# A change to a kernel

A Trainium2 kernel in Tile. Each change is traced through the code before it is run; then its result is given, and at the end why.

## The inputs

From the reference program:

~~~python
D_MODEL = 1024
BATCH = 1
SEQ = 1024
DEPTH = 1
PLE_DIM = 256
MIX_WIDTH = D_MODEL
ATTN_WIDTH = MIX_WIDTH // 2
SGU_WIDTH = MIX_WIDTH - ATTN_WIDTH
HEAD_DIM = 64
N_ATTN_HEADS = ATTN_WIDTH // HEAD_DIM
N_SGU_GROUPS = 4
SGU_GROUP_DIM = SGU_WIDTH // N_SGU_GROUPS
SGU_CHUNK = 128
DILATION_PAIRS = ((128, 1), (512, 4), (2048, 16))
QBLK = 128
D_FF = ((8 * D_MODEL + 3 * 256 - 1) // (3 * 256)) * 256
PROJ_COLS = 3 * ATTN_WIDTH + 2 * SGU_WIDTH
EPS = 1e-6
NEG = -1e30
kernel_name = "hybrid_dilated_attn_gmlp_block"
_drawn_inputs = setup_inputs
def setup_inputs(seed: int = 0) -> dict:
    key = jax.random.key(seed)
    ks = jax.random.split(key, 20)
    f32 = jnp.float32
    def nrm(k, shape, scale):
        return jax.random.normal(k, shape, f32) * scale
    def gain(k, shape):
        return 1.0 + 0.05 * jax.random.normal(k, shape, f32)
    L = DEPTH
    return {
        "x": jax.random.normal(ks[0], (BATCH, SEQ, D_MODEL), f32),
        "p": jax.random.normal(ks[1], (DEPTH, BATCH, SEQ, PLE_DIM), f32),
        "ln_pre_mix": gain(ks[2], (L, D_MODEL)),
        "w_in": nrm(ks[3], (L, D_MODEL, PROJ_COLS), D_MODEL ** -0.5),
        "sgu_ln_g": gain(ks[4], (L, SGU_GROUP_DIM)),
        "sgu_ln_b": nrm(ks[5], (L, SGU_GROUP_DIM), 0.02),
        "w_spatial": nrm(ks[6], (L, N_SGU_GROUPS, SGU_CHUNK, SGU_CHUNK), SGU_CHUNK ** -0.5),
        "b_spatial": gain(ks[7], (L, N_SGU_GROUPS, SGU_CHUNK)),
        "attn_out_norm": gain(ks[8], (L, ATTN_WIDTH)),
        "sgu_out_norm": gain(ks[9], (L, SGU_WIDTH)),
        "w_out": nrm(ks[10], (L, MIX_WIDTH, D_MODEL), MIX_WIDTH ** -0.5),
        "ln_post_mix": gain(ks[11], (L, D_MODEL)),
        "ln_pre_ffn": gain(ks[12], (L, D_MODEL)),
        "w_gate_up": nrm(ks[13], (L, D_MODEL, 2 * D_FF), D_MODEL ** -0.5),
        "w_down": nrm(ks[14], (L, D_FF, D_MODEL), D_FF ** -0.5),
        "ln_post_ffn": gain(ks[15], (L, D_MODEL)),
        "w_pe_gate": nrm(ks[16], (L, D_MODEL, D_MODEL), D_MODEL ** -0.5),
        "b_pe_gate": nrm(ks[17], (L, D_MODEL), 0.02),
        "w_pe_proj": nrm(ks[18], (L, PLE_DIM, D_MODEL), PLE_DIM ** -0.5),
    }
def setup_inputs(seed=0):
    import zlib
    import numpy as np
    out = dict(_drawn_inputs(seed))
    spreads = {}
    factors = {'sgu_ln_g': 15.116, 'sgu_ln_b': 30.38, 'b_pe_gate': 29.152, 'b_spatial': 4.555}
    for name, (base, spread) in spreads.items():
        noise = np.random.default_rng([zlib.crc32(name.encode()), seed]).standard_normal(out[name].shape)
        drawn = base * np.exp(spread * noise) if base else spread * noise
        out[name] = __import__('jax').numpy.asarray(drawn.astype(out[name].dtype))
    for name, factor in factors.items():
        out[name] = (out[name] * factor).astype(out[name].dtype)
    return out
~~~

## The kernel

This version passes the check below. Parts that the changes do not touch are left out, as marked.

~~~python
import bisect
import heapq
from contextlib import ExitStack
import numpy as np
import concourse.bass as bass
import concourse.tile as tile
from concourse import mybir
from concourse._compat import with_exitstack
F32 = mybir.dt.float32
F32R = mybir.dt.float32r
AF = mybir.ActivationFunctionType
ALU = mybir.AluOpType
PSUM = bass.MemoryType.PSUM
P = 128
S = 1024
D = 1024
NT = S // P
KT = D // P
H = 8
HD = 64
AW = 512
# ... lines 22 to 24 left out
PLE = 256
# ... lines 26 to 28 left out
LO, HI = slice(0, 512), slice(512, 1024)
ADD, SUB, MUL = ALU.add, ALU.subtract, ALU.mult
class Buf:
    def __init__(self, kind, shape, dt, name, group):
        self.kind, self.shape, self.dt, self.name, self.group = kind, shape, dt, name, group
        n = int(np.prod(shape[1:]))
        self.unit = n if kind == "P" else max(1, n // 64)
        self.idx = np.arange(n).reshape(shape[1:])
        self.seen, self.real, self.left, self.born, self.last, self.slot = [], None, 0, None, None, None
        self.until, self.ahead = 0.0, 0
class Ref:
    def __init__(self, buf, path, idx, parts, dt):
        self.buf, self.path, self.idx, self.parts, self.dt = buf, path, idx, parts, dt
    def __getitem__(self, key):
        key = key if isinstance(key, tuple) else (key,)
        a, b, _ = key[0].indices(self.parts[1] - self.parts[0])
        parts = (self.parts[0] + a, self.parts[0] + b)
        return Ref(self.buf, self.path + (lambda v: v[key],), self.idx[key[1:]], parts, self.dt)
    def then(self, f, idx=None, dt=None):
        return Ref(self.buf, self.path + (f,), self.idx if idx is None else idx, self.parts, dt or self.dt)
    def f32(self):
        return self.then(lambda v: v.bitcast(F32), dt=F32)
    def split(self, n):
        idx = self.idx.reshape(-1, n)
        return self.then(lambda v: v.rearrange("p (k n) -> p k n", n=n), idx)
    def flat(self):
        return self.then(lambda v: v.rearrange("p a b -> p (a b)"), self.idx.reshape(-1))
# ... lines 56 to 83 left out
class Graph:
    CAP = {"M": 47, "S": 14, "T": 28, "P": 8}
# ... lines 86 to 90 left out
        self.ops, self.all, self.uid, self.limits, self.rank = [], [], 0, {}, 0
# ... lines 92 to 95 left out
    def call(self, engine, what, *args, after=(), **kw):
        o = Op()
        o.i, o.what, o.args, o.kw = len(self.ops), what, args, kw
        o.engines = (engine,) if isinstance(engine, str) else engine
        refs = [v for v in args if isinstance(v, Ref)]
        outs = [kw[k] for k in ("out", "accum_out") if isinstance(kw.get(k), Ref)]
        if "out" not in kw and refs and isinstance(args[0], Ref):
            outs.insert(0, refs.pop(0))
        ins = refs + [v for k, v in kw.items() if isinstance(v, Ref) and k not in ("out", "accum_out")]
        return self.add(o, outs, ins, after)
    def add(self, o, outs, ins, after):
        deps = {id(x): x for x in after}
        o.new = []
        for v in ins + outs:
            m, q = v.mask()
            writes = v.psum or any(v is w for w in outs)
            kept = []
            for x, xm, xq, xw in v.buf.seen:
                if (writes or xw) and xm & m and xq & q:
                    deps[id(x)] = x
                    if writes and not xm & ~m and not xq & ~q and x is not o:
                        continue
                kept.append((x, xm, xq, xw))
            kept.append((o, m, q, writes))
            if v.buf.born is None:
                assert writes, f"{v.buf.name} is read before it is written"
                v.buf.born = o.i
                self.all.append(v.buf)
                if v.buf.kind in self.CAP:
                    o.new.append(v.buf)
            v.buf.seen, v.buf.last = kept, o.i
        deps.pop(id(o), None)
        o.deps = list(deps.values())
        o.users, o.rank = [], self.rank + o.i
        o.bufs = list({id(v.buf): v.buf for v in ins + outs if v.buf.kind in self.CAP}.values())
        for b in o.bufs:
            b.left += 1
        self.price(o, outs, ins)
        self.ops.append(o)
        return o
    def price(self, o, outs, ins):
        o.cost, o.port, o.table, o.bytes, o.sure = {}, {}, None, 0, 0.0
        n = max([v.n for v in outs[:1] + ins[:1]])
        for e in o.engines:
            port = False
            if e == "tensor":
                n = ins[1].n
                if o.what == "transpose":
                    busy, done = 0.110, 0.27
                elif ins[0].dt == F32R:
                    busy = max(0.110, (n + 32) / 2400.0)
                    done = n / 2400.0 + 0.18
                else:
                    busy = 0.222 if n <= P else n * 4 / 2400.0
                    done = busy + 0.16
            elif e == "vector":
# ... lines 152 to 157 left out
                done = busy
                busy -= 0.06
                port = n > 16 and not any(v.psum for v in tensors) and bool(tensors)
            elif e == "scalar":
                done = n / 1200.0 + (0.16 if ins[0].psum else 0.19)
                busy = done - 0.08
                if isinstance(o.kw.get("bias"), Ref):
                    done, busy = done + 0.093, busy + 0.093
                if "accum_out" in o.kw:
                    done, busy = done + 0.1, busy + 0.09
                o.table = TABLES.get(next((a for a in o.args if isinstance(a, AF)), None))
            elif e == "gpsimd":
# ... lines 170 to 173 left out
                done, port = busy, n > 16
            else:
                size = [v for v in outs + ins if isinstance(v, Ref) and v.buf.kind in "MSTC"][0]
                o.bytes = size.n * 4 * (size.parts[1] - size.parts[0])
                busy, done = 0.45, 0.0
            o.cost[e], o.port[e] = (busy, done), port
    def order(self):
        ops = self.ops
        n = len(ops)
        for o in ops:
            o.waits = len(o.deps)
            for d in o.deps:
                d.users.append(o)
        live = {k: np.zeros(n + 1, int) for k in self.CAP}
        for o in ops:
            for b in o.new:
                live[b.kind][o.i : b.last + 1] += 1
        for k, v in live.items():
            if v.max() > self.CAP[k]:
                raise ValueError(f"{k}: {v.max()} tiles at {int(v.argmax())}, {ops[int(v.argmax())].what}")
        early = {k: np.zeros(n + 1, int) for k in self.CAP}
        free = {k: [(0.0, s) for s in range(c)] for k, c in self.CAP.items()}
        group = {}
        engines = ("tensor", "vector", "scalar", "gpsimd", "sync")
        at = dict.fromkeys(engines, 0.0)
        port, dma, table, lanes = 0.0, 1.5, 0, [0.0] * 8
        waiting = {e: [] for e in engines}
        coming, events = [], [0.0]
        done, first = [False] * n, 0
        def release(o):
            ready = {}
            for e in o.engines:
                ready[e] = max([d.end + (LATENCY[e] if d.engine != e else 0.0) for d in o.deps], default=0.0)
                if e in ("tensor", "vector") and o.deps:
                    own = [d for d in o.deps if d.engine == e]
                    other = [d.end + LATENCY[e] for d in o.deps if d.engine != e]
                    ready[e] = max(other + [d.start + d.cost[e][0] for d in own], default=0.0)
                    o.sure = max(other, default=-1.0) + self.MARGIN
                heapq.heappush(coming, (ready[e], o.rank, o.i, e))
# ... lines 213 to 216 left out
        def fits(o, now):
            new = [b for b in o.bufs if b.slot is None]
            if o.i > first + self.WINDOW and new:
                return False
            for b in new:
                if not free[b.kind] or free[b.kind][0][0] > now:
                    return False
                if b.group in self.limits and group.get(b.group, 0) >= self.limits[b.group]:
                    if first < o.i:
                        return False
            for kind in {b.kind for b in new}:
                born = [b.born for b in new if b.kind == kind]
                if first < max(born):
                    used = live[kind][first : max(born)] + early[kind][first : max(born)]
# ... lines 231 to 233 left out
        def pick(e, now):
            best = None
            front = ops[first]
            for rank, i in waiting[e][: self.LOOK[e]] + [(front.rank, first)] * ((front.rank, first) in waiting[e]):
                o = ops[i]
# ... lines 239 to 248 left out
        for o in ops:
# ... lines 250 to 253 left out
        while left:
            if not events:
                raise ValueError(f"stuck at {ops[first].what} {first}")
# ... lines 257 to 259 left out
            while coming and coming[0][0] <= now + 1e-9:
                _, rank, i, e = heapq.heappop(coming)
                if ops[i].start is not None:
                    continue
                bisect.insort(waiting[e], (rank, i))
            for e in engines:
                if at[e] > now + 1e-9 or not waiting[e]:
                    continue
                o = pick(e, now)
                if o is None:
                    continue
                busy, took = o.cost[e]
                o.start, o.engine = now, e
                if o.table and o.table != table:
                    busy, took, table = busy + 1.4, took + 1.4, o.table
                at[e] = now + busy
                if e == "sync":
                    dma = max(dma, now + 0.4) + o.bytes / 330e3
                    o.end = dma + 1.7
                    lanes = lanes[1:] + [o.end]
                    at[e] = max(at[e], lanes[0])
                else:
                    o.end = now + took
# ... lines 283 to 289 left out
                for b in o.new:
                    b.slot = heapq.heappop(free[b.kind])[1]
                    group[b.group] = group.get(b.group, 0) + 1
                    b.ahead = first
                    early[b.kind][first : b.born] += 1
                for b in o.bufs:
                    b.left -= 1
                    b.until = max(b.until, o.end)
                    if not b.left:
                        heapq.heappush(free[b.kind], (b.until, b.slot))
                        group[b.group] -= 1
                        live[b.kind][b.born : b.last + 1] -= 1
                        early[b.kind][b.ahead : b.born] -= 1
                        heapq.heappush(events, b.until)
                done[o.i] = True
                left -= 1
                while first < n and done[first]:
                    first += 1
                for u in o.users:
                    u.waits -= 1
                    if not u.waits:
                        release(u)
                heapq.heappush(events, at[e])
                heapq.heappush(events, now + 0.02)
        return sorted(ops, key=lambda o: (o.start, o.i))
    def issue(self, tc, ctx):
        nc = tc.nc
        pools = {}
        for k in self.CAP:
            space = {"space": PSUM} if k == "P" else {}
            pools[k] = ctx.enter_context(tc.tile_pool(name=f"pool_{k.lower()}", bufs=1, **space))
        fixed = ctx.enter_context(tc.tile_pool(name="fixed", bufs=1))
        for b in self.all:
            if b.kind == "C":
                b.real = fixed.tile(b.shape, b.dt, name=b.name)
            elif b.kind == "D":
                b.real = tc.dram_tile(b.shape, b.dt, name=b.name)
        for o in self.order():
# ... lines 328 to 334 left out
def hybrid_block(ctx: ExitStack, tc, a, out):
    G = Graph()
    def M(dt=F32, shape=(P, 1024), group=None):
        return G.buf("M", shape, dt, group)
    def SM(dt=F32, shape=(P, 512), group=None):
        return G.buf("S", shape, dt, group)
    def PB(shape=(P, 512), group=None):
        return G.buf("P", shape, F32, group)
    def T1(n=1):
        return G.buf("T", (P, 8))[:, :n]
    def C(shape):
        return G.buf("C", shape)
    def DR(shape):
        return G.buf("D", shape)
    def pe(what, *args, **kw):
        return G.call("tensor", what, *args, **kw)
    def dve(what, **kw):
        return G.call("vector", what, **kw)
    def load(dst, src, rate=1.0):
        o = G.call("sync", "dma_start", dst, src)
        o.bytes /= rate
        return o
    def tt(dst, x, y, op=ADD, engines="vector"):
        return G.call(engines, "tensor_tensor", out=dst, in0=x, in1=y, op=op)
    def copy(dst, src):
        return G.call("scalar", "copy", dst, src)
    def act(dst, src, f, **kw):
        return G.call("scalar", "activation", dst, src, f, **kw)
    def split(hi, lo, x, engines="vector"):
        copy(hi, x)
        tt(lo, x, hi.f32(), SUB, engines)
# ... lines 366 to 377 left out
    def load_raw(piece, group="raw"):
        n, parts = piece
        raws = []
        for part in parts:
            raw = M(group=group)
# ... lines 383 to 390 left out
    def split_raw(raws, n, engines="vector", gains=None):
        got = []
        for raw in raws:
# ... lines 394 to 406 left out
    ident, mhalf = C([P, P]), C([P, 8])
# ... lines 408 to 419 left out
    def norm_apply(dst, x, rstd, g):
        dve("scalar_tensor_tensor", out=dst, in0=x, scalar=rstd, in1=g, op0=MUL, op1=MUL)
    def transposed(src, n, group=None):
        ps = PB((P, n, P), group)
        for j in range(n):
            pe("transpose", ps[:, j, :], src[:, j * P : (j + 1) * P], ident)
        return ps
    def mm3(ps, l, r, first, last, **kw):
        pe("matmul", ps, l[0], r[0], start=first, stop=False, **kw)
        pe("matmul", ps, l[0], r[1], start=False, stop=False, **kw)
        pe("matmul", ps, l[1], r[0], start=False, stop=last, **kw)
    def gemm(ps, terms):
        for i, (l, r) in enumerate(terms):
            mm3(ps, l, r, i == 0, i == len(terms) - 1)
        return ps
    def run(gen):
        for _ in gen:
            pass
    class Feat:
        def __init__(self):
            self.t, self.half = {}, {}
        def put(self, key, t, src):
            if key not in self.t:
                self.t[key] = [tuple(M(F32R, (P, 2, 512)) for _ in range(2)) for _ in range(2)]
            c = slice((t % 4) * P, (t % 4 + 1) * P)
            for i in range(2):
                copy(self.t[key][i][0][:, :, c], src[:, 2 * i : 2 * i + 2, :])
            for i in range(2):
                hi, lo = self.t[key][i]
                tt(lo[:, :, c], src[:, 2 * i : 2 * i + 2, :], hi[:, :, c].f32(), SUB)
        def tok(self, key, t, k):
            c = slice((t % 4) * P, (t % 4 + 1) * P)
            return tuple(x[:, k % 2, c] for x in self.t[key][k // 2])
        def wide(self, key, k):
            return tuple(x[:, k % 2, :] for x in self.t[key][k // 2])
        def first(self, t, halves):
            if t % 2 == 0:
                self.half[t] = [M(F32, (P, 2, 512)) for _ in range(2)]
            for j, v in enumerate(halves):
# ... lines 459 to 477 stand in the diff
            tt(b(0, 0), b(0, 1), b(0, 0))
        if q == 5:
            tt(tmp, b(1, 1), b(0, 0), SUB)
            tt(b(1, 0), b(1, 0), b(0, 0), SUB)
        return tmp if q == 5 else b(*{1: (0, 0), 2: (1, 0), 3: (1, 1), 4: (1, 0), 6: (0, 0), 7: (0, 1)}[q])
    ORDER = (1, 2, 6, 5, 7, 3, 4)
    x = a["x"][0]
    g_raw, g_pre = M()[:1, :], M()
    ones = SM()[:1, :P]
    G.call("vector", "memset", ones, 1.0)
    load(g_raw, a["ln_pre_mix"])
    xts = {}
    def x_load(t):
        xts[t] = M()
        load(xts[t], x[t * P : (t + 1) * P, :])
    x_load(0)
    load(ident, a["c_ident"])
# ... lines 495 to 498 left out
    wv_raw.append(load_raw(piece_a(w_in, 1024, 1), None))
    for t in range(4, 6):
        x_load(t)
    for cs in (LO, HI):
        ps = PB()
        pe("matmul", ps, ones, g_raw[:, cs], start=True, stop=True)
        G.call("vector", "tensor_copy", g_pre[:, cs], ps)
    A = Feat()
    def x_chain(t):
        xt, xn = xts.pop(t), [SM(), SM()]
# ... lines 509 to 515 stand in the diff
        load(vd[t * P : (t + 1) * P], v)
    vd, sgud = DR([S, AW]), DR([S, AW])
    ppd, h1d = DR([S, D]), DR([S, D])
    sd = {q: DR([NG * P, 512]) for q in range(1, 8)}
    x_chain(0)
    wv1 = split_raw(wv_raw[0], 512, EITHER)
    x_chain(1)
    wv2 = split_raw(wv_raw[1], 512, EITHER)
# ... lines 524 to 529 left out
    for r1, r2 in zip(*wv_raw):
        for cs in (LO, HI):
            tt(r2[:, cs], r2[:, cs], r1[:, cs], SUB, EITHER)
    wvd = split_raw(wv_raw[1], 512, EITHER)
    for t in range(4, NT):
# ... lines 535 to 538 left out
    def spatial_weights():
        wsp, crow, causal = SM(F32, (P, 4, P)), SM()[:12, :P], SM()[:, :P]
        load(causal, a["c_causal"])
        bcast(lng, a["sgu_ln_g"][0])
        bcast(lnb, a["sgu_ln_b"][0])
        for i, v in enumerate((a["b_spatial"][0], a["attn_out_norm"].rearrange("o (k p) -> (o k) p", p=P),
                               a["sgu_out_norm"].rearrange("o (k p) -> (o k) p", p=P))):
            load(crow[4 * i : 4 * i + 4], v)
        load(wsp, a["w_spatial"][0].rearrange("g i j -> i g j"))
        ps = PB((P, 4, P))
        for g in range(4):
            pe("transpose", ps[:, g, :], wsp[:, g, :], ident)
        tt(wmT, ps, causal.over(4), MUL)
        pb = PB()[:, :12]
        pe("transpose", pb, crow, ident[:12, :12])
        G.call("vector", "tensor_copy", cols, pb)
    spatial_weights()
    def z_norm(z):
# ... lines 557 to 561 left out
        rs = rstd_from(mv[:, :, 1], 4, 1.0)
# ... lines 563 to 567 left out
    def mix(t, z, u):
        ps = PB((P, 4, P))
# ... lines 570 to 574 left out
        load(sgud[t * P : (t + 1) * P], u)
    def in_products(c0, c1, mm):
        raws = {}
        for q in ORDER:
            for j, c in {1: ((0, 0),), 2: ((1, 0),), 6: ((0, 1), (1, 1))}.get(q, ()):
                raws[j, c] = load_raw(piece_a(w_in, (c0, c1)[c], j))
            if q in (1, 2, 5):
                got = [PB() for _ in range(4)]
                if q == 1:
                    one = got
                else:
                    two = got
            banks = two if q in (2, 5, 3) else one
            for k in range(4):
                tmp = SM() if q == 5 else None
                w = winograd_b(q, lambda j, c: raws[j, c][k // 2][:, k % 2 * 512 : k % 2 * 512 + 512], tmp)
                hl = M(F32R, (P, 2, 512), "whl")
                split(hl[:, 0], hl[:, 1], w)
                for i in range(4):
                    mm(q, banks[i], i, k, q in (1, 2, 5) and k == 0, k == 3, hl)
            yield q, banks
    zs, us = {}, {}
    def zu_mm(q, ps, i, k, first, last, hl):
        mm3(ps, A.tok(q, i, k), (hl[:, 0], hl[:, 1]), first, last, skip_group_check=True)
    def gelu(v, src):
        AFTER["gelu"] = act(v, src, AF.Gelu_apprx_tanh)
    for q, banks in in_products(2048, 1536, zu_mm):
        for i in range(4):
            if q in (1, 6, 5):
                v, t = {1: (zs, i), 6: (us, i), 5: (us, i + 4)}[q]
                v[t] = SM()
                copy(v[t], banks[i])
            elif q == 4:
                zs[i + 4] = SM()
                gelu(zs[i + 4], banks[i])
            else:
                v = {2: zs, 3: us}.get(q, us)[i + 4 * (q == 7)]
                tt(v, banks[i], v)
                gelu(v, v)
            if q in (2, 4):
                z_norm(zs[i + 4 * (q == 4)].split(P))
# ... lines 616 to 652 stand in the diff
    def softmax(ps, e, bias, nmax, dsum):
        dve("tensor_tensor_reduce", out=e, in0=ps, in1=bias, scale=-1.0, scalar=3.0e38, op0=ADD, op1=ALU.min,
            accum_out=nmax)
        AFTER["exp"] = act(e, e, AF.Exp, bias=nmax, scale=-1.0, accum_out=dsum, after=[AFTER["gelu"]])
# ... lines 657 to 670 stand in the diff
                nmax, dsum = T1(), den[:, h, i : i + 1]
            else:
                c = 4 * hh + i - 4
                nmax, dsum = (v[:, c : c + 1] for v in stats[pr][:2])
            softmax(ps, e[:, at : at + n], bias[:, 512:768] if i == 4 else bias[:, 512 - n : 512], nmax, dsum)
            for j in range(j0, i + 1):
                blocks.setdefault(j, {})[ii] = e[:, at + (j - j0) * P : at + (j - j0 + 1) * P]
            at += n
        po = PB(group="av")[:, :256]
        order = sorted(blocks, key=lambda j: (len(blocks[j]) < 2, j))
        for b in range(0, len(order), 3 if Pq == 2 else 2):
            ps = PB((P, 4, P), "turn")
            places, n = [], 0
            for j in order[b : b + (3 if Pq == 2 else 2)]:
                for ii in sorted(blocks[j]):
                    pe("transpose", ps[:, n + ii - min(blocks[j]), :], blocks[j][ii], ident)
                places.append((j, min(blocks[j]), n, len(blocks[j])))
                n += len(blocks[j])
            eh, el = SM(F32R, (P, 4, P)), SM(F32R, (P, 4, P))
# ... lines 690 to 696 stand in the diff
        if Pq not in att:
# ... lines 698 to 719 stand in the diff
        ps = PB((P, 4, P), "turn")
        for c in range(4):
            pe("transpose", ps[:, c, :], e[:, c, :], ident)
        eh, el = SM(F32R, (P, 4, P)), SM(F32R, (P, 4, P))
        split(eh.flat(), el.flat(), ps.flat())
        po = PB((P, 4, P), "av")
        for c in range(4):
# ... lines 727 to 734 stand in the diff
            load(std[pr][x * S : (x + 1) * S].then(lambda u: u.rearrange("(h s c) -> s h c", h=2, c=4)),
                 v.then(lambda u: u.rearrange("p (h c) -> p h c", c=4)))
        rows16 = SM()[:16, :P]
        load(rows16, std[pr][: 2 * S].then(lambda u: u.rearrange("(r p) -> r p", p=P)))
        ps = PB(group="turn")[:, :16]
        pe("transpose", ps, rows16, ident[:16, :16])
        nm2, d2, nm, w1, w2 = (T1(8) for _ in range(5))
        G.call("vector", "tensor_copy", nm2, ps[:, :8])
        G.call("vector", "tensor_copy", d2, ps[:, 8:])
        tt(nm, nm1, nm2, ALU.min)
        for w, v, d in ((w1, nm1, d1), (w2, nm2, d2)):
            tt(w, nm, v, SUB)
            AFTER["exp"] = act(w, w, AF.Exp, after=[AFTER["gelu"]])
            tt(d, d, w, MUL)
        tt(d1, d1, d2)
        dve("reciprocal", out=d1, in_=d1)
        o2 = far.pop(pr)
        for w in (w1, w2):
            tt(w, w, d1, MUL)
        heads = lambda v: v.then(lambda u: u.rearrange("p t (h d) -> p t h d", d=HD))
        for k in range(2):
            wide = lambda w, k=k: w.then(lambda u: u.rearrange("p (h t) -> p t h", t=4)[:, 2 * k : 2 * k + 2, :]
                                         .unsqueeze(3).to_broadcast([P, 2, 2, HD]))
            o1, of = heads(att[2 + k][:, :, pr * P : (pr + 1) * P]), heads(o2[:, 2 * k : 2 * k + 2, :])
            tt(o1, o1, wide(w1), MUL)
            tt(of, of, wide(w2), MUL)
            tt(o1, o1, of)
    gain = {}
    def group_chain(v, junk):
        rstd = rstd_from(sumsq(v, junk), 1, AW)
        hl = M(F32R, (P, 2, 4, P))
        split(hl[:, 0], hl[:, 1], transposed(v, 4))
        return rstd, hl
    def half_terms(hl, wp):
        return [((hl[:, 0, k], hl[:, 1, k]), wp[k]) for k in range(4)]
    ws, wa, part = [], [], {}
    def gated(t):
        if t == 0:
            ws.extend(weights(piece_a(w_out, nh * 512, 1), sgu_gain) for nh in range(2))
        v = SM()
        load(v, sgud[t * P : (t + 1) * P])
        part[t] = M()
        rstd, hl = group_chain(v, part[t][:, LO])
        for nh, cs in enumerate((LO, HI)):
            act(part[t][:, cs], gemm(PB(group="fill"), half_terms(hl, ws[nh])), AF.Copy, scale=rstd)
            yield 12
    p, wpp = a["p"][0][0], []
    def ple(t):
        if t == 0:
            wpp.extend(weights(piece_r(w_pp, 0)))
        pt = SM()[:, :PLE]
        load(pt, p[t * P : (t + 1) * P, :])
        ps = PB((P, 2, P), "fill")
        for k in range(2):
            pe("transpose", ps[:, k, :], pt[:, k * P : (k + 1) * P], ident)
        pair = SM(F32R, (P, 2, PLE))
        split(pair[:, 0], pair[:, 1], ps.flat())
        for cs in (LO, HI):
            ps = gemm(PB(group="fill"), [
                (tuple(pair[:, i, k * P : (k + 1) * P] for i in range(2)), tuple(v[:, cs] for v in wpp[k]))
                for k in range(2)
            ])
            pp = SM()
            copy(pp, ps)
            load(ppd[t * P : (t + 1) * P, cs], pp)
            yield 7
    F, kept = Feat(), {}
    def attn_out(t):
        if t == 0:
            wa.extend(weights(piece_a(w_out, nh * 512, 0), attn_gain) for nh in range(2))
            for n, src in (("post", "ln_post_mix"), ("ffn", "ln_pre_ffn")):
                gain[n] = M()
                bcast(gain[n], a[src][0])
        rstd, hl = group_chain(att[t // 2][:, t % 2], SM())
        for nh, cs in enumerate((LO, HI)):
            ps = gemm(PB(), half_terms(hl, wa[nh]))
            dve("scalar_tensor_tensor", out=part[t][:, cs], in0=ps, scalar=rstd, in1=part[t][:, cs], op0=MUL, op1=ADD)
    def h_chain(t):
        xt, f, m = M(), M(), part[t]
        load(xt, x[t * P : (t + 1) * P, :])
        norm_apply(m, m, rstd_from(sumsq(m, f), 1, D), gain["post"])
        tt(m, m, xt, ADD, EITHER)
# ... lines 817 to 823 stand in the diff
    def block(n, q):
        tmp = SM(F32, (P, 4, P)) if q == 5 else None
        return winograd_b(q, lambda j, c: raws[n][j].split(2 * P)[:, :, c * P : (c + 1) * P], tmp)
    def product(n, q, s, ps, first):
        hl = M(F32R, (P, 2, 4, P), "whl")
        split(hl[:, 0], hl[:, 1], s)
# ... lines 830 to 853 stand in the diff
            copy(u, one)
            product(n, 2, block(n, 2), two, True)
            tt(gate0, two, u)
        act(gate0, gate0, AF.Silu, after=[AFTER["exp"]])
        def read(dst, ps):
            if p1 is None:
                copy(dst, ps)
            else:
                tt(dst, ps, p1)
        product(n, 6, block(n, 6), one, p1 is not None)
        read(u, one)
        three, up1, gate1 = PB(), SM(), SM()
        product(n, 5, block(n, 5), three, True)
        read(up1, three)
        product(n, 7, block(n, 7), one, False)
        tt(up1, one, up1)
        product(n, 3, block(n, 3), three, False)
        tt(u, three, u)
        tt(gate0, gate0, u, MUL)
        product(n, 4, block(n, 4), one, False)
        if p1 is not None:
            tt(gate1, one, p1)
        AFTER["silu"] = act(gate1, one if p1 is None else gate1, AF.Silu)
        tt(gate1, gate1, up1, MUL)
        g = slice((n // 2) * P, (n // 2 + 1) * P)
        if n % 2 == 0:
            y_even[:] = gate0, gate1
            load(sd[1][g], gate0)
        else:
            (e0, e1), (y0, y1) = y_even, (gate0, gate1)
            load(sd[2][g], y0)
            load(sd[4][g], y1)
            s1, s2, s4 = SM(), SM(), SM()
            for q, dst, v, w, op in ((5, s1, e1, y1, ADD), (7, e1, e0, e1, SUB), (6, s2, s1, e0, SUB),
                                     (3, s4, y0, s2, SUB)):
                tt(dst, v, w, op)
                load(sd[q][g], dst)
    def chain(*gens):
        for g in gens:
            yield from g
    def feed(fill, n):
        while n > 0:
            got = next(fill, None)
# ... lines 897 to 928 stand in the diff
    others = chain(*(ple(t) for t in range(NT)), *(gated(t) for t in range(NT)))
    def rows_out(*ts):
# ... lines 931 to 948 stand in the diff
        gate_up(n)
    acc, w_raw = [M() for _ in range(NT)], {}
    USED = {1: ((0, 0),), 2: ((1, 0),), 6: ((0, 1), (1, 1))}
    one = [PB() for _ in range(4)]
    for q in ORDER:
        if q in (2, 5):
            two = [PB() for _ in range(4)]
        banks = two if q in (2, 5, 3) else one
        for g in range(NG):
            for j, c in USED.get(q, ()):
                cs = slice(c * 512, (c + 1) * 512)
                if (g, j) not in w_raw:
                    w_raw[g, j] = M()
                load(w_raw[g, j][:, cs], w_dn[(2 * g + j) * P : (2 * g + j + 1) * P, cs])
            tmp = SM() if q == 5 else None
            s = winograd_b(q, lambda j, c: w_raw[g, j][:, c * 512 : (c + 1) * 512], tmp)
            if g % 2 == 0:
                n = min(2, NG - g)
                r = M(F32, (P, 2, 512), "raw")
                load(r[:, :n], sd[q][g * P : (g + n) * P].then(lambda v: v.rearrange("(g p) c -> p g c", p=P)))
            sv, tv = M(F32R, (P, 2, 512), "whl"), M(F32R, (P, 2, 512), "whl")
            split(sv[:, 0], sv[:, 1], r[:, g % 2])
            split(tv[:, 0], tv[:, 1], s)
# ... lines 972 to 974 left out
        for i in range(4):
            low, high = acc[i], acc[4 + i]
            dst = {1: low[:, LO], 2: low[:, LO], 6: low[:, HI], 3: low[:, HI],
                   5: high[:, HI], 7: high[:, HI], 4: high[:, LO]}[q]
            if q in (1, 6, 5, 4):
                copy(dst, banks[i])
            else:
                tt(dst, banks[i], dst)
    g_pf, b_pe = M(), M()
# ... lines 984 to 986 left out
    def ffn_out(t):
        y, h1, pp = acc[t], M(), M()
# ... lines 989 to 997 left out
    def embed(t, nh, n, h2, hT, pp):
        for c in range(0, 512, n):
            cs = slice(nh * 512 + c, nh * 512 + c + n)
# ... lines 1001 to 1015 left out
    G.limits = {"raw": 8, "whl": 10, "wsum": 3, "fill": 2, "score": 3, "av": 2, "turn": 2}
    with tc.manual_schedule():
        G.issue(tc, ctx)
def shape_constants():
    row = np.arange(P)[:, None]
    slopes = 2.0 ** -(np.arange(H) + 1.0)
    def bias(dist, keep=True):
# ... lines 1023 to 1027 left out
    far = 4 * P + 4 * (row - np.arange(P)[None, :])
# ... lines 1029 to 1053 left out
~~~

## The check

Each version is built for the chip and then run in the instruction-level simulator with its race detector on. The run must end, and the outputs must be finite and agree with the reference within bounds. A version can fail by a data race, a semaphore race, a deadlock, NaN or inf, wrong values, a read of memory that it has not written, or a refusal by the build. The simulator fills memory that was never written with NaN and refuses most reads of bytes that still belong to an earlier tile. Tile gives a tile its slot at its first write; tiles of one tag take their slots in the order in which the code first writes them, while other ready work may be reordered; a deadlock over slots is found when the kernel is built. The race detector takes semaphore waits and drains, with what follows from them, as order. Queue order serves between TensorE's matmuls and transposes, except in the row-tile case below; on another engine it does not order a compute instruction's write after an earlier compute instruction's read, whatever the distance. It also counts as data races, when nothing orders them, two engines on one PSUM bank and 32-partition quadrant, reads included; two matmuls from different row tiles of one tiling mode into one bank and quadrant; and two Pool instructions in which different Q7 cores both read or both write the same 16 partitions, the cores being counted from each operand's start partition. A wait on an engine's compute instruction covers its earlier compute instructions. Most reads of SBUF or PSUM bytes last written under another tensor's name are refused, padding included.

## Change 1, to the kernel above

~~~diff
--- before.py
+++ after.py
@@ -459,19 +459,19 @@
                 ps = transposed(v, 4)
                 copy(self.half[t // 2 * 2][j][:, t % 2], ps.flat())
                 self.put(1 + j, t, ps)
-        def second(self, t, halves):
+        def second(self, t, halves, order=(6, 5, 7, 3, 4)):
             x1, x2 = (v[:, t % 2].split(P) for v in self.half[(t - 4) // 2 * 2])
-            x3, s1, s2, s3, s4 = (SM(F32, (P, 4, P)) for _ in range(5))
-            ps = transposed(halves[0], 4)
-            copy(x3, ps)
-            tt(s3, x1, ps, SUB)
+            x3, s1, s2 = (SM(F32, (P, 4, P)) for _ in range(3))
+            copy(x3, transposed(halves[0], 4))
             ps = transposed(halves[1], 4)
-            self.put(4, t, ps)
             tt(s1, ps, x3)
             tt(s2, s1, x1, SUB)
-            tt(s4, x2, s2, SUB)
-            for q, v in ((5, s1), (6, s2), (3, s4), (7, s3)):
-                self.put(q, t, v)
+            for q in order:
+                if q == 7:
+                    tt(x3, x1, x3, SUB)
+                if q == 3:
+                    tt(s2, x2, s2, SUB)
+                self.put(q, t, {6: s2, 5: s1, 7: x3, 3: s2, 4: ps}[q])
     def winograd_b(q, b, tmp):
         if q == 6:
             tt(b(0, 1), b(1, 1), b(0, 1), SUB)
@@ -509,7 +509,7 @@
         rstd = rstd_from(sumsq(xt, M()), 1, D)
         for v, cs in zip(xn, (LO, HI)):
             norm_apply(v, xt[:, cs], rstd, g_pre[:, cs])
-        (A.first if t < 4 else A.second)(t, xn)
+        (A.first if t < 4 else A.second)(t, xn, *([(4, 5, 6, 3, 7)] if t >= 4 else []))
     def v_out(t, terms):
         v = SM()
         copy(v, gemm(PB(), [(A.tok(q, t, k), w[k]) for q, w in terms for k in range(4)]))
@@ -616,37 +616,55 @@
             if q in (3, 4):
                 t = i + 4 * (q == 4)
                 mix(t, zs.pop(t).split(P), us.pop(t))
-    qf, kf = [M() for _ in range(4)], [M() for _ in range(4)]
+    qk_low, qk_high = [M(F32, (P, 2, 512)) for _ in range(4)], [M(F32, (P, 2, 512)) for _ in range(4)]
+    qd, kd = DR([AW, 512]), DR([AW, S])
     def qk_mm(q, ps, i, k, first, last, hl):
         cs = slice(i * P, (i + 1) * P)
         mm3(ps, (hl[:, 0, cs], hl[:, 1, cs]), A.wide(q, k), first, last, skip_group_check=True)
     for q, banks in in_products(0, AW, qk_mm):
         for i in range(4):
-            dst = {1: qf[i][:, LO], 2: qf[i][:, LO], 6: kf[i][:, LO], 3: kf[i][:, LO],
-                   5: kf[i][:, HI], 7: kf[i][:, HI], 4: qf[i][:, HI]}[q]
+            low, high, rs = qk_low[i], qk_high[i], slice(i * P, (i + 1) * P)
+            dst = {1: low[:, 0], 2: low[:, 0], 6: low[:, 1], 3: low[:, 1], 5: high[:, 1], 7: high[:, 1], 4: high[:, 0]}[q]
             if q in (1, 6, 5, 4):
                 copy(dst, banks[i])
             else:
                 tt(dst, banks[i], dst)
+            if q in (3, 7, 4):
+                load({3: kd[rs, LO], 7: kd[rs, HI], 4: qd[rs]}[q], dst)
     qk = {}
-    def prepare(pr):
-        (qh, ql), (kh, kl) = hl = [(M(F32R), M(F32R)) for _ in range(2)]
-        for cs in (LO, HI):
-            G.call("scalar", "mul", qh[:, cs], qf[pr][:, cs], HD**-0.5)
-            dve("scalar_tensor_tensor", out=ql[:, cs], in0=qf[pr][:, cs], scalar=HD**-0.5, in1=qh[:, cs].f32(),
-                op0=MUL, op1=SUB)
-            split(kh[:, cs], kl[:, cs], kf[pr][:, cs])
+    def stacked(q, k):
         top, bot = slice(0, HD), slice(HD, P)
-        q1, k1, l1 = M(F32R), M(F32R), M(F32R)
+        both, ql = M(F32R, (P, 2, 512)), SM(F32R)
+        qh, q1 = both[:, 0], both[:, 1]
+        G.call("scalar", "mul", qh, q, HD**-0.5)
+        dve("scalar_tensor_tensor", out=ql, in0=q, scalar=HD**-0.5, in1=qh.f32(), op0=MUL, op1=SUB)
+        n = 512 * len(k)
+        if n == 512:
+            pairs = [M(F32R, (P, 2, 512)) for _ in range(2)]
+            (kh, kl), (k1, l1) = ((v[:, 0], v[:, 1]) for v in pairs)
+        else:
+            kh, kl, k1, l1 = (M(F32R) for _ in range(4))
+        for i, v in enumerate(k):
+            cs = slice(i * 512, (i + 1) * 512)
+            split(kh[:, cs], kl[:, cs], v)
+        load(q1[bot].f32(), qh[bot].f32(), 0.6)
+        load(q1[top].f32(), ql[bot].f32(), 0.6)
+        load(qh[bot].f32(), ql[top].f32(), 0.6)
         for dst, src in ((k1, kh), (l1, kl)):
-            load(dst[bot].f32(), src[bot].f32(), 0.75)
-            load(dst[top].f32(), src[bot].f32(), 0.75)
-        load(q1[bot].f32(), qh[bot].f32(), 0.75)
-        load(q1[top].f32(), ql[bot].f32(), 0.75)
-        load(kh[bot].f32(), kh[top].f32(), 0.75)
-        load(kl[bot].f32(), kl[top].f32(), 0.75)
-        load(qh[bot].f32(), ql[top].f32(), 0.75)
-        qk[pr] = ((qh, kh, kl), (q1, k1, l1))
+            load(dst[bot].f32(), src[bot].f32(), 0.6)
+            load(dst[top].f32(), src[bot].f32(), 0.6)
+        load(kh[bot].f32(), kh[top].f32(), 0.6)
+        load(kl[bot].f32(), kl[top].f32(), 0.6)
+        return (qh, kh, kl), (q1, k1, l1)
+    def prepare_low(pr):
+        low = qk_low[pr]
+        qk[pr] = stacked(low[:, 0], [low[:, 1]])
+    def prepare_high(pr):
+        rs = slice(pr * P, (pr + 1) * P)
+        q, k = SM(), M()
+        load(q, qd[rs])
+        load(k, kd[rs])
+        qk[pr] = stacked(q, [k[:, LO], k[:, HI]])
     den, rden = C([P, H, 4]), C([P, H, 4])
     att, far, stats = {}, {}, {}
     std = [DR([4 * S]) for _ in range(4)]
@@ -657,14 +675,14 @@
     def passes(ps, q, k, l):
         pe("matmul", ps, q, k, start=True, stop=False)
         pe("matmul", ps, q, l, start=False, stop=True)
-    def unit(pr, hh, Pq, vhl, bias):
+    def unit(pr, hh, Pq, vs, bias):
         h = 2 * pr + hh
         q2, k2, l2 = qk[pr][hh]
         e, at, blocks = M(), 0, {}
         for ii, i in enumerate((2 * Pq, 2 * Pq + 1)):
             j0 = 0 if Pq < 2 else 3 if i == 4 else 4
             n = (i + 1 - j0) * P
-            qs, ks = slice(i * P, (i + 1) * P), slice(j0 * P, (i + 1) * P)
+            qs, ks = slice(i % 4 * P, (i % 4 + 1) * P), slice(j0 * P, (i + 1) * P)
             ps = PB(group="score")[:, :n]
             passes(ps, q2[:, qs], k2[:, ks], l2[:, ks])
             if Pq < 2:
@@ -690,7 +708,7 @@
             split(*(v.flat()[:, : n * P] for v in (eh, el, ps)))
             for j, i0, at, w in places:
                 for s, ee in ((0, eh), (1, el)):
-                    pe("matmul", po[:, i0 * P : (i0 + w) * P], vhl[:, j, :], ee.flat()[:, at * P : (at + w) * P],
+                    pe("matmul", po[:, i0 * P : (i0 + w) * P], vs[j], ee.flat()[:, at * P : (at + w) * P],
                        start=j == order[0] and s == 0, stop=j == order[-1] and s == 1)
         oT = SM()[:, :256]
         copy(oT, po)
@@ -698,22 +716,22 @@
             att[Pq] = M(F32, (P, 2, AW))
         c = pr * P + hh * HD
         dst = att[Pq][:, :, c : c + HD]
-        turn_back(oT, dst, 2)
+        turn_back(lambda ii: oT[:, ii * P : (ii + 1) * P], dst, 2)
         if Pq < 2:
             t0 = 2 * Pq
             dve("reciprocal", out=rden[:, h, t0 : t0 + 2], in_=den[:, h, t0 : t0 + 2])
             tt(dst, dst, rden[:, h, t0 : t0 + 2].along(HD), MUL)
-    def turn_back(oT, dst, n):
+    def turn_back(src, dst, n):
         pt = PB((P, n, P), "turn")
         for ii in range(n):
-            pe("transpose", pt[:, ii, :], oT[:, ii * P : (ii + 1) * P], ident)
+            pe("transpose", pt[:, ii, :], src(ii), ident)
         copy(dst, pt[:, :, HD:])
         tt(dst, pt[:, :, :HD], dst)
     def far_unit(pr, hh, vc, bias):
         q2, k2, l2 = qk[pr][hh]
         e, ps = SM(F32, (P, 4, P)), PB((P, 4, P), "score")
         for c in range(4):
-            passes(ps[:, c, :], q2[:, 512 + c :: 4], k2[:, c:512:4], l2[:, c:512:4])
+            passes(ps[:, c, :], q2[:, c::4], k2[:, c:512:4], l2[:, c:512:4])
         for c in range(4):
             nmax, dsum = (v[:, 4 * hh + c : 4 * hh + c + 1] for v in stats[pr][2:])
             softmax(ps[:, c, :], e[:, c, :], bias[:, 768:896], nmax, dsum)
@@ -727,8 +745,8 @@
             pe("matmul", po[:, c, :], vc[:, c, :], eh[:, c, :], start=True, stop=False)
             pe("matmul", po[:, c, :], vc[:, c, :], el[:, c, :], start=False, stop=True)
         oT = SM()
-        copy(oT.then(lambda v: v.rearrange("p (s c) -> p c s", c=4)), po)
-        turn_back(oT, far[pr][:, :, hh * HD : (hh + 1) * HD], 4)
+        copy(oT.split(4), po.then(lambda v: v.rearrange("p c s -> p s c")))
+        turn_back(lambda ii: oT[:, ii * P : (ii + 1) * P], far[pr][:, :, hh * HD : (hh + 1) * HD], 4)
     def merge(pr):
         nm1, d1, nmf, df = stats.pop(pr)
         for x, v in enumerate((nmf, df)):
@@ -817,7 +835,7 @@
         load(h1d[t * P : (t + 1) * P], m)
         norm_apply(m, m, rstd_from(sumsq(m, f), 1, D), gain["ffn"])
         kept[t] = m
-    raws, early, y_even = {}, {}, []
+    raws, early, y_even = {}, set(), []
     def halves_of(t):
         m = kept.pop(t)
         return m[:, LO], m[:, HI]
@@ -830,24 +848,31 @@
         for k in range(4):
             mm3(ps, (hl[:, 0, k], hl[:, 1, k]), F.wide(q, k), first and k == 0, k == 3,
                 skip_group_check=True)
+    EARLY = 20
+    FB, FH, FF2, FA, FO, FP = 36, 0, 48, (100, 90, 60, 60), 100, 1
+    TODO = (((0, "far"), ("h", 0)), ((0, "far"), ("h", 1)), ((0, 2), ("h", 2)), ((0, 2), ("h", 3)), ((0, 3), ("f", 0)),
+            ((0, 3), ("f", 1)), ((1, "far"), ("f", 2)), ((1, "far"), ("f", 3)))
+    ed = {n: DR([2 * P, 512]) for n in range(EARLY)}
     def first_products(n):
-        both = M(F32, (P, 2, 512)) if n < 5 else None
-        p1, gate0 = early[n] = (both[:, 0], both[:, 1]) if both else (SM(), SM())
-        raw = M(F32, (P, 8, P), "raw")
+        p1, gate0, raw = SM(), SM(), M(F32, (P, 8, P), "raw")
         load(raw, rows(w_gu, 0, 8, n * P, P))
-        ps = PB()
+        ps = PB(group="fill")
         product(n, 1, raw[:, :4], ps, True)
         copy(p1, ps)
+        load(ed[n][:P], p1)
         yield 12
-        ps = PB()
+        ps = PB(group="fill")
         product(n, 2, raw[:, 4:], ps, True)
         tt(gate0, ps, p1)
+        load(ed[n][P:], gate0)
+        early.add(n)
         yield 12
     def gate_up(n):
         raws[n] = load_raw(piece_2(w_gu, n * P, FF + n * P))
         if n in early:
-            (u, gate0), one, p1 = early.pop(n), PB(), None
-            p1, u = u, SM()
+            one, u, gate0, p1 = PB(), SM(), SM(), SM()
+            load(p1, ed[n][:P])
+            load(gate0, ed[n][P:])
         else:
             one, two, u, gate0, p1 = PB(), PB(), SM(), SM(), None
             product(n, 1, block(n, 1), one, True)
@@ -897,32 +922,48 @@
             if got is None:
                 return
             n -= got
-    def attention(pr, fills, then):
-        v = M(F32, (P, 8, P))
-        load(v, vd[:, pr * P : (pr + 1) * P].then(lambda x: x.rearrange("(j p) c -> p j c", p=P)))
-        biases, vhls = [], []
+    vcd = [[DR([512, P]) for _ in range(2)] for _ in range(4)]
+    def v_halves(dst, v, hh):
+        split(dst[:, :, 0:HD], dst[:, :, HD:], v[:, :, hh * HD : (hh + 1) * HD])
+    def load_v(pr, rs):
+        v = SM(F32, (P, 4, P))
+        load(v, vd[rs, pr * P : (pr + 1) * P].then(lambda x: x.rearrange("(j p) c -> p j c", p=P)))
+        return v
+    def fed(fills, share):
+        for fill, n in fills:
+            feed(fill, n * share)
+    def first_half(pr, fills, then):
+        v, b, vs = load_v(pr, slice(0, 512)), M(F32, (P, 2, 512)), []
+        load(b, a["c_bias"][2 * pr : 2 * pr + 2, :, :512].rearrange("h p c -> p h c"))
         for hh in range(2):
-            b = M()[:, :896]
+            vhl = SM(F32R, (P, 4, P))
+            v_halves(vhl, v, hh)
+            load(vcd[pr][hh].then(lambda u: u.rearrange("(j p) d -> p j d", p=P)), vhl.f32())
+            vs.append({j: vhl[:, j, :] for j in range(4)})
+        for step in (0, 1):
+            for hh in range(2):
+                unit(pr, hh, step, vs[hh], b[:, hh])
+                fed(fills, (0.15, 0.35)[step])
+            if step in then:
+                then[step]()
+    def second_half(pr, fills, then):
+        v, v3, vs, biases = load_v(pr, slice(512, S)), SM(F32R, (P, 2, P)), [], []
+        for hh in range(2):
+            b, vhl = M()[:, :896], M(F32R, (P, 8, P))
             load(b, a["c_bias"][2 * pr + hh])
+            load(vhl[:, :4, :].f32(), vcd[pr][hh].then(lambda u: u.rearrange("(s c) d -> s c d", c=4)))
+            load(v3[:, hh, :].f32(), vcd[pr][hh][384:512])
+            v_halves(vhl[:, 4:, :], v, hh)
             biases.append(b)
-            vhl = M(F32R, (P, 8, P))
-            split(vhl[:, :, 0:HD], vhl[:, :, HD:], v[:, :, hh * HD : (hh + 1) * HD])
-            vhls.append(vhl)
-        vcs = []
-        for vhl in vhls:
-            vcd, vc = DR([512, P]), SM(F32R, (P, 4, P))
-            load(vcd.then(lambda u: u.rearrange("(j p) d -> p j d", p=P)), vhl[:, :4, :].f32())
-            load(vc.f32(), vcd.then(lambda u: u.rearrange("(s c) d -> s c d", c=4)))
-            vcs.append(vc)
+            vs.append({3: v3[:, hh, :], "far": vhl[:, :4, :], **{j: vhl[:, j, :] for j in range(4, 8)}})
         stats[pr], far[pr] = [T1(8) for _ in range(4)], SM(F32, (P, 4, P))
-        for step in (0, 1, "far", 2, 3):
+        for step in ("far", 2, 3):
             for hh in range(2):
                 if step == "far":
-                    far_unit(pr, hh, vcs[hh], biases[hh])
+                    far_unit(pr, hh, vs[hh]["far"], biases[hh])
                 else:
-                    unit(pr, hh, step, vhls[hh], biases[hh])
-                for fill, share in fills:
-                    feed(fill, share * {0: 3, 1: 7, "far": 5, 2: 4, 3: 7}[step] / 52.0)
+                    unit(pr, hh, step, vs[hh], biases[hh])
+                fed(fills, {"far": 0.15, 2: 0.12, 3: 0.23}[step])
             if step in then:
                 then[step]()
         merge(pr)
@@ -931,18 +972,33 @@
         for t in ts:
             attn_out(t)
             h_chain(t)
-    prepare(0)
-    for pr in range(3):
-        attention(pr, [(others, (40, 60, 110)[pr])], {1: lambda: prepare(pr + 1)})
-    attention(3, [(others, 104)], {"far": lambda: rows_out(0, 1), 2: lambda: rows_out(2, 3)})
+    prepare_low(0)
+    for pr in range(4):
+        nxt = (lambda: prepare_low(pr + 1)) if pr < 3 else (lambda: prepare_high(0))
+        first_half(pr, [(others, FA[pr])], {0: nxt})
+    ahead = chain(*(first_products(n) for n in range(EARLY)))
+    todo = {}
+    for at, do in TODO:
+        todo.setdefault(at, []).append(do)
+    for pr in range(4):
+        then = {}
+        for step in ("far", 2, 3):
+            def hook(pr=pr, step=step):
+                for name, t in todo.get((pr, step), ()):
+                    if name == "h":
+                        rows_out(t)
+                    else:
+                        F.first(t, halves_of(t))
+                if step == 2 and pr < 3:
+                    prepare_high(pr + 1)
+            then[step] = hook
+        second_half(pr, [(others, FO)] + ([(ahead, FB)] if pr >= FP else []), then)
     run(others)
-    ahead = chain(*(first_products(n) for n in range(7)))
-    for t in range(4):
-        rows_out(t + 4)
-        F.first(t, halves_of(t))
-    feed(ahead, 24)
     for t in range(4, NT):
-        feed(ahead, 24)
+        feed(ahead, FH)
+        rows_out(t)
+    for t in range(4, NT):
+        feed(ahead, FF2)
         F.second(t, halves_of(t))
     run(ahead)
     for n in range(NN):
~~~

### Trace

1. Diff in order.
 - `Feat.second`: three SM tiles instead of five, in-place updates, an `order` argument.
 - `x_chain`: passes order (4,5,6,3,7).
 - q/k products: `qk_low` and `qk_high` M tiles, stores to DRAM `qd` and `kd`.
 - `stacked`, `prepare_low`, `prepare_high` replace `prepare`.
 - `unit`, `turn_back`, `far_unit`: v as a dict, `i % 4` for q columns, transposed PSUM read into `oT`.
 - `early` becomes a set. `first_products` spills to `ed[n]`, PSUM group "fill"; `gate_up` reloads.
 - `attention` splits into `first_half` and `second_half`, with `vcd` in DRAM.
 - The driver uses `TODO`, `FA`, `FO`, `FB`, `FP`, and hooks after steps.

2. Does `second` overwrite a value still needed? `s1 = ps + x3` and `s2 = s1 - x1` come before the loop. For A, the order is 4, 5, 6, 3, 7. Put 6 reads `s2`, and then `tt(s2, x2, s2, SUB)` makes the old `s4`. `x3 = x1 - x3` is the old `s3`, and `x3` has no later reader in its old form. In the default order 6 also precedes 3, and `ps` only stays alive until put 4. The values match the old ones.

3. Are the q/k stores final values? In ORDER (1,2,6,5,7,3,4), `low[:, 1]` is copied at 6 and finished at 3, when `kd[rs, LO]` is stored. `high[:, 1]` is copied at 5 and finished at 7, stored to `kd[rs, HI]`. `high[:, 0]` is written at 4 and stored to `qd[rs]`. `low[:, 0]` is finished at 2. For i=0 the rows are 0..127, for i=3 they are 384..511, within 512 rows. All bytes of `qd` and `kd` are written before `prepare_high`.

4. `stacked` moves. `q1[bot]` takes `qh[bot]` before `load(qh[bot].f32(), ql[top].f32(), 0.6)` overwrites it, and `add` records that read-then-write pair. The k copies read `src[bot]` before `kh[bot]` is replaced. `qh` and `q1` are disjoint halves of `both`; in the low case `kh` and `kl` are halves of `pairs[0]`, `k1` and `l1` of `pairs[1]`. Every half is filled on 128 partitions.

5. Column ranges. Low half: i=3 uses q columns 384..511 and k columns 0..511, inside 512. High half: i=4 uses q 0..127 and k 384..639; i=7 uses q 384..511 and k 512..1023. `far_unit` takes `q2[:, c::4]`, 128 columns of the high q tile, and `k2[:, c:512:4]`, 128 columns of low k. `bias` in `first_half` has 512 columns, and `i == 4` never occurs there. These agree with the old indices.

6. V operands. `vcd` row j*128+p is written in `first_half`; `vcd[pr][hh][384:512]` is block 3, which goes to `v3[:, hh]`. `vhl[:, :4]` holds tokens 4s+c and `vhl[:, 4:]` holds blocks 4..7. The keys used by step 2 are 3, 4 and 5, by step 3 they are 4..7. All exist and are written. The new `copy(oT.split(4), po...)` fills `oT[4s+c]` from `po[c, s]`, a ScalarE read of PSUM, which the Trainium skill (PSUM — Partial Sum Buffer) allows.

7. Does `rows_out(0)` find `part[0]`? `others` is worth 8*14 + 8*24 = 304 units. `first_half` shares sum to 2*(0.15+0.35) = 1, so at least 100+90+60+60 = 310 units are asked for, and `feed` only overshoots. Every `part[t]` exists before `second_half(0)`. `att[0]` and `att[1]` have all four pairs by then. This place closes.

8. When does `ahead` first run, and are its operands written? The driver passes `[(ahead, FB)] if pr >= FP`, with `FP` = 1 and `FB` = 36. So the first feed is in `second_half(1)`. Hooks by then: at (0,"far") rows 0 and 1, at (0,2) rows 2 and 3, at (0,3) `F.first(0)` and `F.first(1)`. `F.first(2)` and `F.first(3)` belong to (1,"far").

9. Trip through `second_half(1)`, step "far". With hh=0, `far_unit` is called, then `fed(fills, {"far": 0.15, ...}[step])`. The amount for `ahead` is 36*0.15 = 5.4, above zero, so `next(fill, None)` runs `first_products(0)` up to its first `yield 12`. That includes `product(n, 1, raw[:, :4], ps, True)`. With hh=1, another 5.4 runs the second part, `product(n, 2, ...)`. Only after the hh loop comes `if step in then: then[step]()`, which calls `F.first(2)` and `F.first(3)`.

10. What does that product read? `mm3(..., F.wide(q, k), ...)`, with `wide` returning `x[:, k % 2, :]`: all 512 columns of hi and lo. `put` writes only `c = slice((t % 4) * P, (t % 4 + 1) * P)`, so t=0 and t=1 have written columns 0..255. Columns 256..511 of `F.t[1]` have no writer yet, and the same holds for `F.t[2]` in the second part.

11. Could something else stop or mend this? The assertion in `add` is `v.buf.born is None`, a test per buffer; the buffer was born at `F.first(0)`, so it is silent. Could the scheduler move the later puts ahead of the matmul? The matmul is earlier in `G.ops`, and the puts of t=2 and t=3 write columns it reads, so `add` makes them depend on it. The read precedes the writes on every schedule. The M slots have carried A's tiles, weights and raws, so columns 256..511 hold an earlier tile's bytes, or NaN fill at best. Both are a read the simulator objects to.

12. The remaining places, briefly. `ed[n]` rows 0..127 and 128..255 are both stored before `gate_up` loads them; EARLY = 20 is below NN = 2816/128 = 22. `p1 is not None` keeps the start flag on product 6 for the reloaded case. At the early product, M tiles come to roughly 5 for qk, 4 for v and bias, 2 att, 6 part, 10 for `wa` and gains, 8 for F and 2 for half, plus raw and whl: about 39 of 47. The exact peak elsewhere cannot be formed, since `weights` is left out; a refusal there stays only possible.

13. Weighing. The layout changes hold. The certain fault is the order of feed and hook in `second_half(1)`: `first_products(0)` reads the second half of the columns of `F.t[1]` before `F.first(2)` and `F.first(3)`. It is met on every schedule, and before any output could be compared. A build refusal over M tiles ranks below it. The forecast is a refused read of unwritten or foreign bytes.

Verdict before the run: it reads memory that it has not written, or goes out of bounds (chance of passing: 4 in 100).

### Result

The version read memory that it had not written, or went out of bounds.

~~~text
RuntimeError: Attempt to read data for sbuf tensor m_952_4162 (id: 679) accessed memory that's potentially conflicting with
  - m_857_3355 (line 329, id: 542)
~~~

## Trying a fix

Steps 9 to 11 found it. The read SBUF tensor `m_952_4162` (id 679) is most likely a `F.t[1]` tile, with columns 256 to 511 unwritten. `m_857_3355` (id 542) is the earlier tile whose bytes remain there; its line 329 is left out. `F.first(2)` and `F.first(3)` must precede the feed.

~~~diff
--- before.py
+++ after.py
@@ -852,5 +852,5 @@
     FB, FH, FF2, FA, FO, FP = 36, 0, 48, (100, 90, 60, 60), 100, 1
     TODO = (((0, "far"), ("h", 0)), ((0, "far"), ("h", 1)), ((0, 2), ("h", 2)), ((0, 2), ("h", 3)), ((0, 3), ("f", 0)),
-            ((0, 3), ("f", 1)), ((1, "far"), ("f", 2)), ((1, "far"), ("f", 3)))
+            ((0, 3), ("f", 1)), ((0, 3), ("f", 2)), ((0, 3), ("f", 3)))
     ed = {n: DR([2 * P, 512]) for n in range(EARLY)}
     def first_products(n):
~~~

All four `F.first` calls now run in the hook at (0, 3), before `second_half(1)` feeds `ahead`, so products 1 and 2 read 512 written columns. Rows 2 and 3 are in `kept` since (0, 2). Two `half` tiles come earlier, but two `kept` tiles end earlier, and pair 0's biases and values are dead there. A hidden M count or a stuck slot order remains possible, though less likely than a pass. Chance of passing: 84 in 100.

The patched version passed the check.

The run confirms that the earlier place for `("f", 2)` and `("f", 3)` is enough; it does not identify `m_952_4162`, and the patched version was not run on a chip. The patch cures the fault: all 512 columns are written before product 1. It gives up only the later place of those two calls, behind pair 1's "far" units. By the order in the code a larger `FP` would also put the feed behind the four calls; that was not run. With `FP` = 0 the first feed would come before any `F.first`, and `F.wide(1, k)` would find no key in `self.t`, so the build itself would stop.

## Why change 1 failed

The rule comes from the check and the message: most reads of bytes that still belong to an earlier tile are refused, and this one was. Before the change, the driver ran `F.first` for all four `t` before `feed(ahead, 24)`, so each column of the wide operand had its writer first. By the code a chip would be harmed too, multiplying stale columns into `p1` and `gate0`; not run.

The trace in hindsight. Steps 8 to 11 decided it, and they hold. Recounted: `others` is 8 × 14 + 8 × 24 = 304 against 310 asked, 5.4 per feed of `ahead` at step "far", NN = 22 from 2816/128. The M count of about 39 in step 12 leaned on the left-out `weights`; the failing version reached the simulator and the patched version passed, so the doubt about a refusal for space is settled for both. Step 11 left open whether earlier bytes or NaN would be met: the message names an earlier tile's memory.

To carry over. When work is interleaved ahead of its producers, run the feed and hook order by hand and compare the full width each consumer reads with the slices written so far; a check that a buffer was born does not cover its parts.
